# A change to a kernel

A Trainium2 kernel in raw Bass. Each change is traced through the code before it is run; then its result is given, and at the end why.

## The inputs

From the reference program:

~~~python
D_MODEL = 1024
BATCH = 1
SEQ = 256
DEPTH = 2
HEAD_DIM = 64
N_Q_HEADS = 8
N_KV_HEADS = 2
GQA_GROUP = N_Q_HEADS // N_KV_HEADS
WINDOW = 128
ROPE_THETA = 10000.0
RET_HEADS = 4
RET_QK_DIM = 128
RET_V_DIM = 2 * RET_QK_DIM
RET_CHUNK = 128
RET_THETA = 10000.0
D_FF = 4 * D_MODEL
EPS = 1e-6
ATT_Q = N_Q_HEADS * HEAD_DIM
ATT_KV = N_KV_HEADS * HEAD_DIM
RET_QK = RET_HEADS * RET_QK_DIM
RET_V = RET_HEADS * RET_V_DIM
SPLIT_SIZES = (ATT_Q, ATT_KV, ATT_KV, RET_QK, RET_QK, RET_V, RET_V, D_MODEL, D_MODEL)
W_IN = sum(SPLIT_SIZES)
SPLIT_POINTS = tuple(int(v) for v in np.cumsum(SPLIT_SIZES)[:-1])
ATT_WIDTH = D_MODEL // 2
HEAD_DIM_2 = 128
ATT_HEADS = ATT_WIDTH // HEAD_DIM_2
ROT_DIM = HEAD_DIM_2 // 4
ROPE_THETA_2 = 500000.0
MOBA_BLOCK = 256
MOBA_TOPK = 3
Q_CHUNK = 128
POOL_WIDTH = D_MODEL // 2
POOL_WINDOWS = (2, 4, 8, 16)
POOL_GROUPS = len(POOL_WINDOWS)
POOL_GROUP_W = POOL_WIDTH // POOL_GROUPS
EVEN_IN = 4 * ATT_WIDTH + 2 * POOL_WIDTH
S5_STATE = 64
def setup_inputs(seed=0):
    out = dict(first_inputs(seed))
    for name, value in second_inputs(seed + 1).items():
        if name != "x":
            out[name + "_2"] = value
    return out
def setup_inputs(seed=0):
    import zlib
    import numpy as np
    out = dict(_drawn_inputs(seed))
    spreads = {}
    factors = {'o_lam_re_2': 8.0,
     'o_b_re_2': 2.979,
     'o_b_im_2': 3.315,
     'o_c_re_2': 2.919,
     'o_c_im_2': 3.127,
     'o_glu_b_2': 8.0,
     'o_ln_b_2': 8.0}
    for name, (base, spread) in spreads.items():
        noise = np.random.default_rng([zlib.crc32(name.encode()), seed]).standard_normal(out[name].shape)
        drawn = base * np.exp(spread * noise) if base else spread * noise
        out[name] = jnp.asarray(drawn.astype(out[name].dtype))
    for name, factor in factors.items():
        out[name] = (out[name] * factor).astype(out[name].dtype)
    return out
~~~

## The kernel

This version passes the check below. Parts that the changes do not touch are left out, as marked.

~~~python
from contextlib import ExitStack
import concourse.bass as bass
import numpy as np
from concourse import mybir
F32 = mybir.dt.float32
F32R = mybir.dt.float32r
ALU = mybir.AluOpType
ACT = mybir.ActivationFunctionType
AX_X = mybir.AxisListType.X
P = 128
D = 1024
SEQ = 256
DEPTH = 2
T = SEQ // P
KD = D // P
COLS = 512
KP = 4
EPS = 1e-6
FF = 4 * D
F_GROUPS = FF // COLS
HEAD = 64
Q_HEADS = 8
KV_HEADS = 2
PAIRS = Q_HEADS // 2
RET_HEADS = 4
RET_QK = 128
RET_V = 256
ATT2_HEADS = 4
ROT2 = 32
POOL_WINDOWS = (2, 4, 8, 16)
POOL_PAD = 16
# ... lines 32 to 34 left out
CONV_K = 31
PE_CONV = 2
CHUNK = 11
CHUNKS = -(-PE_CONV * CONV_K // CHUNK)
HALF = 4
TWO_PI = 6.2831850
TO_TURNS = float(np.float32(1.0 / (2.0 * np.pi)))
ROUND = 12582912.0
NEG = -1e30
RQ, RK, AQ, AKV, RV0, RV1, RG0, RG1, GA0, GA1, GB0, GB1 = range(12)
W_IN_START = (768, 1280, 0, 512, 1792, 2304, 2816, 3328, 3840, 4352, 4864, 5376)
W_IN_GROUPS = len(W_IN_START)
AKV_WIDTH = 256
PIECE_A = 2 * W_IN_GROUPS
PIECE_B = PIECE_A + 2
PIECE_O = PIECE_B + 4
PIECE_MLP = PIECE_O + 4
UP_PIECE = [PIECE_MLP] + [PIECE_MLP + 4 * f - 2 for f in range(1, F_GROUPS)]
DOWN_PIECE = [PIECE_MLP + 4 + 4 * f for f in range(F_GROUPS - 1)] + [PIECE_MLP + 4 * F_GROUPS - 2]
ARENA = 19968
PIECES = PIECE_MLP + 4 * F_GROUPS
USE_YA = W_IN_GROUPS
USE_YB = USE_YA + 2
USE_O = USE_YB + 2
USE_UP = USE_O + 2
USES = USE_UP + F_GROUPS
E_PIECE = DEPTH * PIECES
E_OUT_PIECE = E_PIECE + 12
O_PIECE = E_OUT_PIECE + 4
GLU_PIECE = O_PIECE + 10
PW_PIECE = GLU_PIECE + 2
O_OUT_PIECE = PW_PIECE + 1
ALL_PIECES = O_OUT_PIECE + 4
E_USE = DEPTH * USES
E_OUT_USE = E_USE + 6
O_USE = E_OUT_USE + 2
GLU_USE = O_USE + 5
PW_USE = GLU_USE + 2
O_OUT_USE = PW_USE + 1
SU, CA, CB, GC, GD = range(5)
O_START = (0, 1024, 1536, 512, 2048)
NORMS = 2 * DEPTH + 5
POOL_PIECES = (O_OUT_PIECE, O_OUT_PIECE + 1)
RAW_RING = 2
SPLIT_RING = 3
AHEAD = 2
V_MIX, V_MLP, V_PRE, V_LRE, V_LIM, V_PSC, V_D, V_GLUB, V_LNG, V_LNB, V_ROWS = (
    0, 16, 32, 48, 64, 80, 84, 88, 96, 100, 104)
KEPT_TABLES = ("ident", "minus_half", "odd_group_row", "odd_group_state")
# ... lines 84 to 88 left out
    def by_tile(a):
        return np.concatenate([a[t * P:(t + 1) * P] for t in range(T)], axis=1)
# ... lines 91 to 104 left out
    before = np.where(part[None, :] > part[:, None], 0.0, NEG)
# ... lines 106 to 110 left out
    first = np.arange(POOL_PAD)
# ... lines 112 to 116 left out
    at, where = 0, {}
# ... lines 118 to 122 left out
def build_program(nc, ins, consts, where, out):
    ctx = ExitStack()
    with ctx:
        def sb(name, shape, dt=F32):
            return ctx.enter_context(nc.sbuf_tensor(name, shape, dt))
        def sem(name):
            return ctx.enter_context(nc.semaphore(name))
        const = sb("const", [P, consts.shape[1]])
        def tab(name):
            a, b = where[name]
            return const[:, a:b]
        ident = tab("ident")
        FIRST_TABLES = where[KEPT_TABLES[-1]][1]
        conv_diag = const[:, FIRST_TABLES:FIRST_TABLES + 2 * CHUNK * P].rearrange("p (k c) -> p k c", c=P)
        raw = sb("raw", [P, RAW_RING, KP, COLS])
        w_hi = sb("w_hi", [P, SPLIT_RING, KP, COLS], F32R)
        w_lo = sb("w_lo", [P, SPLIT_RING, KP, COLS], F32R)
# ... lines 140 to 144 left out
        uT_hi = sb("uT_hi", [P, KD, SEQ], F32R)
        uT_lo = sb("uT_lo", [P, KD, SEQ], F32R)
# ... lines 147 to 186 left out
        def area(start, *shape):
            n = int(np.prod(shape))
            assert start + n <= ARENA, (start, shape)
            v = arena[:, start:start + n]
            if len(shape) == 2:
                return v.rearrange("p (a b) -> p a b", a=shape[0])
            if len(shape) == 3:
                return v.rearrange("p (a b c) -> p a b c", a=shape[0], b=shape[1])
            return v
# ... lines 196 to 219 left out
        PW = POOL_PAD + SEQ
# ... lines 221 to 242 left out
        g_post = [area(10240, D), area(0, D)]
# ... lines 244 to 251 left out
        CW = CONV_K - 1 + SEQ
# ... lines 253 to 257 left out
        bank = ctx.enter_context(nc.psum_tensor("bank", [P, 8, 512], F32))
        OUT = [bank[:, 0, :], bank[:, 1, :]]
        TURN = [bank[:, i, :] for i in (3, 4, 6, 7)]
        ROWS_T = [bank[:, i, :] for i in (6, 7, 3, 4)]
        ACC = [[bank[:, 2, :], bank[:, 3, :]], [bank[:, 4, :], bank[:, 5, :]]]
# ... lines 263 to 270 left out
        gpost_landed = [sem(f"gpost_landed{i}") for i in range(DEPTH)]
# ... lines 272 to 274 left out
        hi_ready = sem("hi_ready")
        lo_ready = sem("lo_ready")
# ... lines 277 to 289 left out
        turned_hi = sem("turned_hi")
        turned_lo = sem("turned_lo")
# ... lines 292 to 374 left out
        states_ready = sem("states_ready")
# ... lines 376 to 384 left out
            def __init__(self, eng, s):
                self.eng, self.sem, self.n = eng, s, 0
            def mark(self, ins):
                self.n += 1
                ins.then_inc(self.sem, 1)
            def settle(self):
                self.eng.wait_ge(self.sem, self.n)
            def link(self, ins):
                self.mark(ins)
                self.settle()
        def w_in_piece(l, g, half):
            n = AKV_WIDTH if g == AKV else COLS
            w = ins["w_in"][l].rearrange("(k p) n -> p k n", p=P)
            return w[:, half * KP:half * KP + KP, W_IN_START[g]:W_IN_START[g] + n]
        def square_piece(w, c, half):
            return w.rearrange("(k p) n -> p k n", p=P)[:, half * KP:half * KP + KP, c * COLS:(c + 1) * COLS]
# ... lines 401 to 415 left out
        def stat_count(n, t):
            return T * (n if n <= 2 * DEPTH else n - 1) + t + 1
        def piece_split(eng, p):
            if p in POOL_PIECES:
                eng.wait_ge(lo_pool_ready, POOL_PIECES.index(p) + 1)
            else:
                eng.wait_ge(lo_ready, p + 1 - sum(i < p for i in POOL_PIECES))
        def whole(eng, n, t):
            if t == 0:
                eng.wait_ge(out0_done, n + 1)
            else:
                eng.wait_ge(piece_used, last_piece(n) + 1)
# ... lines 428 to 473 left out
        def _(sp):
            for t in range(T):
                sp.dma_start(x[:, t, :], ins["x"][0, t * P:(t + 1) * P, :]).then_inc(x_landed[t], 16)
            n = [0]
            def small_inputs():
                def vector_rows(at, v):
                    v = v.rearrange("(r c) -> r c", c=P)
                    sp.dma_start(rows[at:at + v.shape[0], :], v).then_inc(rows_landed, 16)
                vector_rows(V_MLP, ins["g_mlp"].rearrange("l d -> (l d)"))
                vector_rows(V_PRE, ins["pre_norm_g_2"].rearrange("l d -> (l d)"))
# ... lines 484 to 490 left out
                sp.dma_start(conv_rows[0:CONV_K * HALF, :],
                             ins["o_dw_2"].rearrange("a k (j c) -> (a k j) c", c=P)).then_inc(rows_landed, 16)
                sp.dma_start(log_dt[:, :], ins["o_log_dt_2"].rearrange("a (s g) -> (a s) g", g=2)).then_inc(ldt_landed, 16)
                sp.dma_start(sink[:, :, :].rearrange("p l h -> p (l h)"),
                             ins["sinks"].rearrange("l h -> (l h)").partition_broadcast(P)).then_inc(sink_landed, 16)
            def load(piece):
                if n[0] == RAW_RING:
                    small_inputs()
                if n[0] == 2 * RAW_RING:
                    sp.dma_start(const[:, FIRST_TABLES:], consts[:, FIRST_TABLES:]).then_inc(const_landed, 16)
                slot = n[0] % RAW_RING
                if n[0] >= RAW_RING:
                    piece_split(sp, n[0] - RAW_RING)
                sp.dma_start(raw[:, slot, :, 0:piece.shape[2]], piece).then_inc(raw_landed[slot], 16)
                n[0] += 1
            for l in range(DEPTH):
# ... lines 507 to 515 left out
                for f in range(-2, F_GROUPS):
                    if l == DEPTH - 1 and f == 0:
                        for t in range(T):
                            sp.wait_ge(out_free[t], l * USES + USE_UP)
                        sp.dma_start(g_final, ins["g_final"].partition_broadcast(P)).then_inc(gfinal_landed, 16)
                        for b, w in enumerate(("o_b_re_2", "o_b_im_2")):
                            sp.dma_start(b_in[:, b, :, :], ins[w][0].rearrange("(s g) p i -> (g p) s i", g=2)).then_inc(s5_landed, 16)
                        for b, w in enumerate(("o_c_re_2", "o_c_im_2")):
                            sp.dma_start(c_in[:, b, :, :], ins[w][0].rearrange("(j g) o p -> (g o) j p", g=8)).then_inc(s5_landed, 16)
                    if f >= 0:
                        for c in range(2):
# ... lines 527 to 531 left out
            for g in range(6):
                for half in range(2):
                    load(square_piece(ins["e_w_in_2"][0], (0, 1, 2, 4, 5, 3)[g], half))
                if g == 0:
                    sp.wait_ge(piece_used, E_PIECE)
                    sp.dma_start(pool_w[:, :, :], ins["e_pool_w_2"][0].rearrange("g c d -> c g d")).then_inc(poolw_landed, 16)
            for c in range(2):
                for half in (1, 0):
                    load(square_piece(ins["e_w_out_2"][0], c, half))
            sp.wait_ge(pv2_done, 2)
            sp.dma_start(g_post[0], ins["post_norm_g_2"][0].partition_broadcast(P)).then_inc(gpost_landed[0], 16)
            for g in range(5):
                for half in range(2):
                    load(square_piece(ins["o_w_in_2"][0], O_START[g] // COLS, half))
            for c in range(2):
                load(square_piece(ins["o_glu_w_2"][0], c, 0))
            load(square_piece(ins["o_pw_2"][0], 0, 0))
            for c in range(2):
                for half in range(2):
                    load(square_piece(ins["o_w_out_2"][0], c, half))
            assert n[0] == ALL_PIECES
            sp.wait_ge(states_ready, HALF)
            sp.dma_start(g_post[1], ins["post_norm_g_2"][1].partition_broadcast(P)).then_inc(gpost_landed[1], 16)
            for t in range(T):
                sp.wait_ge(x_final, t + 1)
                sp.dma_start(out[0, t * P:(t + 1) * P, :], x[:, t, :]).then_inc(stored, 16)
            sp.wait_ge(stored, 16 * T)
        @block.tensor
        def _(pe):
            def piece_ready(p):
                piece_split(pe, p)
            def out_ready(n, t):
                if n > 0:
                    pe.wait_ge(out_free[t], n)
            def three(dst, a_hi, a_lo, b_hi, b_lo, start, stop, shared=False):
                pe.matmul(dst, a_hi, b_hi, start=start, stop=False, skip_group_check=shared)
                pe.matmul(dst, a_hi, b_lo, start=False, stop=False, skip_group_check=shared)
                return pe.matmul(dst, a_lo, b_hi, start=False, stop=stop, skip_group_check=shared)
            def tokens_out(n, p0, pieces, in_hi, in_lo, width=COLS, turn=None, halves=(0, 1), rows_ready=None):
                for i in range(pieces):
                    p = p0 + i
                    piece_ready(p)
                    if rows_ready is not None:
                        pe.wait_ge(cat_lo, rows_ready[i])
                    s = p % SPLIT_RING
                    for t in range(T):
                        if i == 0:
                            out_ready(n, t)
                        for kk in range(KP):
                            k = halves[i] * KP + kk
                            if turn is not None and t == 0 and k % 2 == 0:
                                pe.wait_ge(turned_lo, 4 * turn + k // 2 + 1)
                            at = slice(t * P, (t + 1) * P)
                            last = three(OUT[t][:, 0:width], in_hi[:, k, at], in_lo[:, k, at],
                                         w_hi[:, s, kk, 0:width], w_lo[:, s, kk, 0:width],
                                         start=(i == 0 and kk == 0), stop=(i == pieces - 1 and kk == KP - 1))
                        if t == 0 and i == pieces - 1:
                            last.then_inc(out0_done, 1)
                    last.then_inc(piece_used, 1)
            def features_out(n, p0, pieces, in_hi, in_lo, turn=None, after=None):
                for i in range(pieces):
                    p = p0 + i
                    piece_ready(p)
                    s = p % SPLIT_RING
                    for j in range(HALF):
                        if i == 0 and j % 2 == 0:
                            out_ready(n, j // 2)
                        for kk in range(KP):
                            k = i * KP + kk
                            if turn is not None and j == 0 and k % 2 == 0:
                                pe.wait_ge(turned_lo, 4 * turn + k // 2 + 1)
                            at = slice(j * P, (j + 1) * P)
                            last = three(OUT[j // 2][:, (j % 2) * SEQ:(j % 2 + 1) * SEQ],
                                         w_hi[:, s, kk, at], w_lo[:, s, kk, at], in_hi[:, k, :], in_lo[:, k, :],
                                         start=(k == 0 and j % 2 == 0), stop=(k == pieces * KP - 1), shared=True)
                        if j == 1 and i == pieces - 1:
                            last.then_inc(out0_done, 1)
                    last.then_inc(piece_used, 1)
                    if after is not None:
                        after(i)
            def turn_rows(src, ready, need):
                for i in range(4):
                    for k in (2 * i, 2 * i + 1):
                        for t in range(T):
                            if k % 2 == 0:
                                pe.wait_ge(ready(t), need(t, i))
                            c = (k % 2) * SEQ + t * P
                            last = pe.transpose(ROWS_T[i][:, c:c + P], src[:, t, k * P:(k + 1) * P], ident)
                    last.then_inc(turned, 1)
            pe.wait_ge(ident_landed, 16)
            pe.wait_ge(mix_landed, 16)
            pe.transpose(bank[:, 5, 0:V_MLP], rows[0:V_MLP, :], ident[0:V_MLP, 0:V_MLP]).then_inc(vec_turned, 1)
            def turn_vectors():
                pe.wait_ge(rows_landed, 16 * 10)
                pe.wait_ge(vec_ready, 1)
                pe.transpose(bank[:, 5, 0:V_ROWS], rows[0:V_ROWS, :], ident[0:V_ROWS, 0:V_ROWS]).then_inc(vec_turned, 1)
                pe.transpose(bank[:, 2, 0:CONV_K * HALF], conv_rows[0:CONV_K * HALF, :],
                             ident[0:CONV_K * HALF, 0:CONV_K * HALF]).then_inc(vec_turned, 1)
                pe.wait_ge(dt_spread, 1)
                pe.transpose(bank[:, 4, 0:S5_TILES], dt_rows[:, :, :].rearrange("s g p -> s (g p)"),
                             ident[0:S5_TILES, 0:S5_TILES]).then_inc(vec_turned, 1)
            def window(l, g):
                if l == 0 and g == 1:
# ... lines 635 to 734 left out
            def mlp_up(l, f):
                features_out(l * USES + USE_UP + f, l * PIECES + UP_PIECE[f], 2, hT_hi, hT_lo,
                             turn=4 * l + 3 if f == 0 else None)
            def mlp_down(l, f):
                pe.wait_ge(up_lo, 2 * (l * F_GROUPS + f + 1))
                for c in range(2):
                    p = l * PIECES + DOWN_PIECE[f] + c
                    piece_ready(p)
                    s = p % SPLIT_RING
                    for t in range(T):
                        for j in range(HALF):
                            k = (f % 2) * HALF + j
                            at = slice(t * P, (t + 1) * P)
                            last = three(ACC[t][c], uT_hi[:, k, at], uT_lo[:, k, at], w_hi[:, s, j, :], w_lo[:, s, j, :],
                                         start=(f == 0 and j == 0), stop=(f == F_GROUPS - 1 and j == HALF - 1))
                    last.then_inc(piece_used, 1)
            for l in range(DEPTH):
                if l == 0:
                    turn_rows(x, lambda t: x_landed[t], lambda t, i: 16)
                else:
                    turn_rows(x, lambda t: x_mlp, lambda t, i: 4 * (l - 1) + 2 * (i // 2) + t + 1)
                for g in range(W_IN_GROUPS):
                    tokens_out(l * USES + g, l * PIECES + 2 * g, 2, hT_hi, hT_lo,
                               width=AKV_WIDTH if g == AKV else COLS, turn=4 * l if g == 0 else None)
                    window(l, g)
                pe.wait_ge(oT_lo, PAIRS * (l + 1))
# ... lines 761 to 771 left out
                mlp_up(l, 0)
                mlp_up(l, 1)
                for f in range(F_GROUPS):
                    mlp_down(l, f)
                    if f + 2 < F_GROUPS:
                        mlp_up(l, f + 2)
            turn_rows(h, lambda t: h_ready, lambda t, i: t + 1)
            for g in range(3):
                tokens_out(E_USE + g, E_PIECE + 2 * g, 2, hT_hi, hT_lo, turn=4 * DEPTH if g == 0 else None)
            pe.wait_ge(rope2_done, 2 * T)
            for i in range(4):
                for j in (2 * i, 2 * i + 1):
                    for t in range(T):
# ... lines 785 to 808 left out
            def values2():
                pe.wait_ge(probs2T_act, 2)
                pe.wait_ge(probs2T_dve, 2)
                for hd in range(ATT2_HEADS):
                    dst = TURN[hd // 2][:, (hd % 2) * SEQ:(hd % 2 + 1) * SEQ]
                    v_at = slice(hd * P, (hd + 1) * P)
                    pe.matmul(dst[:, 0:P], zv[:, 0, v_at], probs2T[:, hd, 0:P], start=True, stop=True)
                    pe.matmul(dst[:, P:SEQ], zv[:, 0, v_at], probs2T[:, hd, P:2 * P], start=True, stop=False)
                    last = pe.matmul(dst[:, P:SEQ], zv[:, 1, v_at], probs2T[:, hd, 2 * P:3 * P], start=False, stop=True)
                    if hd % 2:
                        last.then_inc(pv2_done, 1)
# ... lines 820 to 826 left out
                                        b_pad[:, b, 4 * j:4 * j + 4, :].rearrange("p s i -> p (s i)"), ident)
                last.then_inc(s5_turned, 1)
            for b in range(2):
                for j in range(HALF):
                    last = pe.transpose(bank[:, 6 + b, j * P:(j + 1) * P], c_pad[:, b, j, :], ident)
                last.then_inc(s5_turned, 1)
            pe.wait_ge(s5_mats, 3)
            turn_rows(h, lambda t: h_ready, lambda t, i: T + t + 1)
            def drive(j):
                if j == 0:
                    pe.wait_ge(s5_mats, 5)
                    for t in range(2):
                        pe.wait_ge(out_free[t], O_USE + SU + 1)
                else:
                    pe.wait_ge(drive_read, j)
                for q in range(4):
                    rows_q = slice(32 * q, 32 * q + 32)
                    for b in range(2):
                        last = pe.matmul(bank[:, 4 + q, b * SEQ:(b + 1) * SEQ], b_mat[rows_q, b, j, :], su[rows_q, j, :],
                                         start=True, stop=True)
                last.then_inc(drive_done, 1)
            def outputs(j):
                pe.wait_ge(states_ready, j + 1)
                if j:
                    pe.wait_ge(y_ready, j)
                for q in range(4):
                    dst = bank[32 * q:32 * q + 32, 2, 0:SEQ]
                    parts = (s5_x[j % 2][0], s5_o[1], s5_o[0], s5_x[j % 2][1])
                    for i, m in enumerate((0, 1, 2, 2)):
                        last = pe.matmul(dst, c_mat[:, m, j, 32 * q:32 * q + 32], parts[i][:, q, :],
                                         start=(i == 0), stop=(i == 3))
                last.then_inc(y_done, 1)
            def convolve(n0, n1):
                pe.wait_ge(conv_gated, 1)
                for n in range(n0, n1):
                    j, k = divmod(n, CONV_K)
                    chunk, i = divmod(n, CHUNK)
                    if i == 0 or n == n0:
                        pe.wait_ge(conv_diag_ready, chunk + 1)
                    mm = pe.matmul(bank[:, 3, j * SEQ:(j + 1) * SEQ], conv_diag[:, (chunk % 2) * CHUNK + i, :],
                                   conv_in[:, j, k:k + SEQ], start=(n == 0), stop=(k == CONV_K - 1), skip_group_check=True)
                    if i == CHUNK - 1 or n == PE_CONV * CONV_K - 1:
                        mm.then_inc(conv_used, 1)
            features_out(O_USE + SU, O_PIECE + 2 * SU, 2, hT_hi, hT_lo, turn=4 * DEPTH + 1)
            features_out(O_USE + CA, O_PIECE + 2 * CA, 2, hT_hi, hT_lo, after=lambda i: drive(0) if i == 0 else None)
# ... lines 872 to 900 left out
        def _(act):
            order = Order(act, act_order)
            copy = ACT.Copy
            def split(p):
                if p >= ALL_PIECES:
                    return
                n = AKV_WIDTH if p < DEPTH * PIECES and p % PIECES in (2 * AKV, 2 * AKV + 1) else COLS
                act.wait_ge(raw_landed[p % RAW_RING], 16 * (p // RAW_RING + 1))
                if p >= SPLIT_RING:
                    act.wait_ge(piece_used, p - SPLIT_RING + 1)
                act.activation(w_hi[:, p % SPLIT_RING, :, 0:n], raw[:, p % RAW_RING, :, 0:n], copy).then_inc(hi_ready, 1)
            def step(p):
                split(p + AHEAD)
            def evacuate(n, dst, func=copy, scale=None):
                for t in range(2):
                    whole(act, n, t)
                    d = dst(t)
                    act.activation(d, OUT[t][:, 0:int(np.prod(d.shape[1:]))] if len(d.shape) == 2 else
                                   OUT[t].rearrange("p (a b) -> p a b", b=d.shape[2]),
                                   func, scale=1.0 if scale is None else scale(t)).then_inc(out_free[t], 1)
            def squares(n, t, c):
                act.activation(h[:, t, c * COLS:(c + 1) * COLS], x[:, t, c * COLS:(c + 1) * COLS], ACT.Square,
                               accum_out=ssq[:, n, t, c:c + 1]).then_inc(sq_done[t], 1)
            def turn_hi(ph, gain=None, scale=1.0):
                for i in range(4):
                    act.wait_ge(turned, 4 * ph + i + 1)
                    if gain is None:
                        last = act.activation(hT_hi[:, 2 * i:2 * i + 2, :].rearrange("p k t -> p (k t)"), ROWS_T[i], copy, scale=scale)
                    else:
                        for k in (2 * i, 2 * i + 1):
                            last = act.activation(hT_hi[:, k, :], ROWS_T[i][:, (k % 2) * SEQ:(k % 2 + 1) * SEQ], copy,
                                                  scale=vec[:, gain + k:gain + k + 1])
                    last.then_inc(turned_hi, 1)
            act.dma_start(const[:, 0:FIRST_TABLES], consts[:, 0:FIRST_TABLES]).then_inc(ident_landed, 16)
            act.dma_start(rows[V_MIX:V_MLP, :], ins["g_mix"].rearrange("l (r c) -> (l r) c", c=P)).then_inc(mix_landed, 16)
            act.wait_ge(vec_turned, 1)
            act.activation(vec[:, 0:V_MLP], bank[:, 5, 0:V_MLP], copy).then_inc(vec_ready, 1)
            act.wait_ge(vec_ready, 1)
            split(0)
            turn_hi(0, gain=V_MIX)
            split(1)
            for t in range(T):
                act.wait_ge(x_landed[t], 16)
                for c in range(2):
                    squares(0, t, c)
            def vectors_turned():
                act.wait_ge(vec_turned, 4)
                act.activation(vec[:, V_MLP:], bank[:, 5, V_MLP:V_ROWS], copy).then_inc(vec_ready, 1)
                act.activation(conv_w[:, :, :].rearrange("p k j -> p (k j)"), bank[:, 2, 0:CONV_K * HALF], copy).then_inc(vec_ready, 1)
                act.activation(s5_dt[:, :], bank[:, 4, 0:S5_TILES], ACT.Exp).then_inc(vec_ready, 1)
                act.wait_ge(vec_ready, 4)
            def window(l, g):
# ... lines 953 to 975 left out
                if 7 <= g < 7 + PAIRS:
                    i = g - 7
                    act.wait_ge(pv_done, l * PAIRS + i + 1)
                    act.activation(uT_hi[:, i, :], bank[:, 3, 0:SEQ], copy).then_inc(oT_hi, 1)
                if 5 <= g < 5 + PAIRS:
                    n = l * PAIRS + g - 5
# ... lines 982 to 995 left out
            def group_out(l, g):
                n = l * USES + g
                def full(t):
                    return rstd[:, 2 * l, t:t + 1]
                def half(t):
                    return half_rstd[:, l, t:t + 1]
# ... lines 1002 to 1013 left out
                elif g in (RG0, RG1):
                    for t in range(T):
                        whole(act, n, t)
                        act.activation(rg_tanh[:, t, :], OUT[t], ACT.Tanh, scale=half(t)).then_inc(tanh_ready, 1)
                elif g in (GA0, GA1):
                    evacuate(n, lambda t: z_ga[:, t, (g - GA0) * COLS:(g - GA0 + 1) * COLS], ACT.Tanh, scale=half)
                else:
                    evacuate(n, lambda t: z_gb[:, t, (g - GB0) * COLS:(g - GB0 + 1) * COLS], ACT.Tanh, scale=half)
            def mlp_square(l, f):
                n = l * USES + USE_UP + f
                for b in range(2):
# ... lines 1025 to 1028 left out
                    if m >= 2:
                        act.wait_ge(up_lo, m - 1)
                    act.activation(relu_buf[:, b, :], OUT[b], ACT.Relu).then_inc(out_free[b], 1)
                    act.wait_ge(out_free[b], n + 1)
                    k = (f % 2) * HALF + 2 * b
# ... lines 1034 to 1115 left out
            def cat_upper(ready, count, dst, src):
                act.wait_ge(ready, count)
                act.activation(dst, src, copy).then_inc(cat_hi, 1)
# ... lines 1119 to 1124 left out
            def post_squares(norm, n, piece, late=()):
                for c in range(2):
                    for i in (2 * c, 2 * c + 1):
                        if piece + i + AHEAD not in late:
                            step(piece + i)
                    for t in range(T):
                        whole(act, n + c, t)
                        act.activation(sq_junk[:, 2 * t + c, :], OUT[t], ACT.Square,
                                       accum_out=ssq[:, norm, t, c:c + 1]).then_inc(sq_done[t], 1)
# ... lines 1134 to 1163 left out
            def conv_diagonals(chunk):
                act.wait_ge(conv_used, chunk - 1)
                for i in range(CHUNK):
                    j, k = divmod(chunk * CHUNK + i, CONV_K)
                    if j < PE_CONV:
                        last = act.activation(conv_diag[:, (chunk % 2) * CHUNK + i, :], ident, copy, scale=conv_w[:, k, j:j + 1])
                last.then_inc(conv_diag_ready, 1)
            def y_upper(j):
                act.wait_ge(y_ready, j + 1)
                act.activation(hT_hi[:, j, :], y_ssm[:, j, :], copy).then_inc(cat_hi, 1)
# ... lines 1174 to 1186 left out
            def glu_gate():
                for b in range(2):
                    whole(act, GLU_USE + 1, b)
                    for j in (2 * b, 2 * b + 1):
                        last = act.activation(glu_s[:, j, :], OUT[b][:, (j % 2) * SEQ:(j % 2 + 1) * SEQ], ACT.Sigmoid,
                                              bias=vec[:, V_GLUB + HALF + j:V_GLUB + HALF + j + 1])
                    last.then_inc(out_free[b], 1)
# ... lines 1194 to 1211 left out
        def _(dve):
            order = Order(dve, dve_order)
            def split(p):
                if p >= ALL_PIECES or p in POOL_PIECES:
                    return
                n = AKV_WIDTH if p < DEPTH * PIECES and p % PIECES in (2 * AKV, 2 * AKV + 1) else COLS
                s = p % SPLIT_RING
                dve.wait_ge(hi_ready, p + 1)
                dve.tensor_tensor(w_lo[:, s, :, 0:n], raw[:, p % RAW_RING, :, 0:n], w_hi[:, s, :, 0:n].bitcast(F32),
                                  ALU.subtract).then_inc(lo_ready, 1)
            def step(p):
                split(p + AHEAD)
            def row_mean(n, t):
                dve.wait_ge(sq_done[t], 2 * n + 2)
                at = mean[:, n, t:t + 1]
                order.link(dve.tensor_tensor(at, ssq[:, n, t, 0:1], ssq[:, n, t, 1:2], ALU.add))
                dve.tensor_scalar(at, at, 1.0 / D, EPS, ALU.mult, ALU.add).then_inc(mean_ready, 1)
            def row_scale(n, t):
                row_mean(n, t)
                dve.wait_ge(rstd_ready, stat_count(n, t))
            def norm(n):
                for t in range(T):
                    row_scale(n, t)
                    dve.tensor_scalar(h[:, t, :], x[:, t, :], rstd[:, n, t:t + 1], None, ALU.mult).then_inc(h_ready, 1)
            def turn_lo(ph, gain=None, scale=1.0):
                for i in range(4):
                    dve.wait_ge(turned_hi, 4 * ph + i + 1)
                    for k in (2 * i, 2 * i + 1):
                        last = dve.scalar_tensor_tensor(
                            out=hT_lo[:, k, :], in0=ROWS_T[i][:, (k % 2) * SEQ:(k % 2 + 1) * SEQ],
                            scalar=scale if gain is None else vec[:, gain + k:gain + k + 1],
                            in1=hT_hi[:, k, :].bitcast(F32), op0=ALU.mult, op1=ALU.subtract)
                    last.then_inc(turned_lo, 1)
            dve.wait_ge(vec_ready, 1)
            split(0)
            turn_lo(0, gain=V_MIX)
            split(1)
            dve.wait_ge(ldt_landed, 16)
            dve.tensor_copy(dt_rows[:, :, :], log_dt[:, :].unsqueeze(2).broadcast_to([S5_TILES, 2, S5_STATE]))\
               .then_inc(dt_spread, 1)
            def softmax(l, i):
                n = l * PAIRS + i
# ... lines 1254 to 1278 left out
            def retention_out(l, t):
                dve.wait_ge(ret_sq, 2 * l + t + 1)
                dve.tensor_scalar(ret_ms[:, t, :], ret_ss[:, t, :], 4.0 / RET_V, 4.0 * EPS, ALU.mult, ALU.add).then_inc(ret_mean, 1)
                dve.wait_ge(ret_scale, 2 * l + t + 1)
                for hd in range(RET_HEADS):
                    at = slice(hd * RET_V, (hd + 1) * RET_V)
                    src = bank[:, ((6, 7), (2, 5))[t][hd // 2], (hd % 2) * RET_V:(hd % 2 + 1) * RET_V]
                    last = dve.scalar_tensor_tensor(out=h[:, t, at], in0=src, scalar=ret_rstd[:, t, hd:hd + 1],
                                                    in1=z_rg[:, t, at], op0=ALU.mult, op1=ALU.mult)
                last.then_inc(r_ready, 1)
# ... lines 1289 to 1322 left out
            def gated(c, z, n):
                for t in range(T):
                    whole(dve, n, t)
                    at = slice(c * COLS, (c + 1) * COLS)
                    dve.scalar_tensor_tensor(out=z[:, t, at], in0=z[:, t, at], scalar=1.0, in1=OUT[t],
                                             op0=ALU.add, op1=ALU.mult).then_inc(out_free[t], 1)
            def mlp_square(l, f):
                n = l * USES + USE_UP + f
                for b in range(2):
                    m = 2 * (l * F_GROUPS + f) + b
                    dve.wait_ge(out_free[b], n + 1)
                    order.link(dve.tensor_tensor(sq_buf[:, b, :], relu_buf[:, b, :], relu_buf[:, b, :], ALU.mult))
                    dve.wait_ge(up_hi, m + 1)
                    k = (f % 2) * HALF + 2 * b
                    dve.tensor_tensor(uT_lo[:, k:k + 2, :].rearrange("p k t -> p (k t)"), sq_buf[:, b, :],
                                      uT_hi[:, k:k + 2, :].bitcast(F32).rearrange("p k t -> p (k t)"), ALU.subtract)\
                       .then_inc(up_lo, 1)
# ... lines 1340 to 1475 left out
            for hd in range(2, 4):
                dve.wait_ge(probs2_turned, hd + 1)
                dve.tensor_copy(probs2T[:, hd, :], TURN[hd][:, 0:384]).then_inc(probs2T_dve, 1)
            def cat_lower(count, dst, hi, src):
                dve.wait_ge(cat_hi, count)
                dve.tensor_tensor(dst, src, hi.bitcast(F32), ALU.subtract).then_inc(cat_lo, 1)
            for b in range(2):
                dve.wait_ge(pool_done, b + 1)
# ... lines 1484 to 1495 left out
                dve.wait_ge(pv2_done, 2)
                dve.wait_ge(out_free[b], E_USE + 6)
                dve.tensor_tensor(mix_tmp[:, 2 * b:2 * b + 2, :].rearrange("p k t -> p (k t)"), TURN[b],
                                  gate_a[:, 2 * b:2 * b + 2, :].rearrange("p k t -> p (k t)"), ALU.mult).then_inc(cat_tmp_ready, 1)
            for i in (0, 1):
                cat_lower(2 + i + 1, uT_lo[:, 2 * i:2 * i + 2, :], uT_hi[:, 2 * i:2 * i + 2, :], mix_tmp[:, 2 * i:2 * i + 2, :])
            def post_norm(n, i, use, piece, ready, late=()):
                dve.wait_ge(gpost_landed[i], 16)
                for c in range(2):
                    for k in (2 * c, 2 * c + 1):
                        if piece + k + AHEAD not in late:
                            step(piece + k)
                    at = slice(c * COLS, (c + 1) * COLS)
                    for t in range(T):
                        dve.wait_ge(sq_done[t], 2 * n + c + 1)
                        dve.tensor_tensor(h[:, t, at], OUT[t], g_post[i][:, at], ALU.mult).then_inc(out_free[t], 1)
                        if c == 0:
                            continue
                        row_scale(n, t)
                        dve.wait_ge(out_free[t], use + 2)
                        dve.scalar_tensor_tensor(out=x[:, t, :], in0=h[:, t, :], scalar=rstd[:, n, t:t + 1], in1=x[:, t, :],
                                                 op0=ALU.mult, op1=ALU.add).then_inc(ready, 1)
            post_norm(2 * DEPTH + 2, 0, E_OUT_USE, E_OUT_PIECE, post_ready)
            norm(2 * DEPTH + 3)
# ... lines 1520 to 1524 left out
            def gate_conv():
                for b in range(2):
                    dve.wait_ge(out_free[b], O_USE + CB + 1)
                c_at = conv_in[:, :, CONV_K - 1:CW]
                dve.tensor_tensor(c_at, c_at, gate_d[:, :, :], ALU.mult).then_inc(conv_gated, 1)
# ... lines 1530 to 1545 left out
            def scan(j):
                for q in range(4):
                    decay = s5_small[:, 2, 4 * j + q:4 * j + q + 1].broadcast_to([P, SEQ])
                    for v in s5_x[j % 2]:
                        last = dve.tensor_tensor_scan(v[:, q, :], decay, v[:, q, :], 0.0, ALU.mult, ALU.add)
                last.then_inc(scans_done, 1)
            def convolve(k0, k1):
                blocks = HALF - PE_CONV
                for k in range(k0, k1):
# ... lines 1555 to 1571 left out
            def outputs(j):
                dve.wait_ge(y_done, j + 1)
                dve.scalar_tensor_tensor(out=y_ssm[:, j, :], in0=su[:, j, :], scalar=vec[:, V_D + j:V_D + j + 1],
                                         in1=bank[:, 2, 0:SEQ], op0=ALU.mult, op1=ALU.add).then_inc(y_ready, 1)
# ... lines 1576 to 1644 left out
            def inverse_root(dst, src, n, done):
                pool.tensor_tensor(dst, src, tab("minus_half")[:, 0:n], ALU.pow).then_inc(done, 1)
            def row_scale(n):
                for t in range(T):
                    pool.wait_ge(mean_ready, stat_count(n, t))
                    if n == 2 * DEPTH:
                        inverse_root(rstd[:, n:n + 2, t], mean[:, n:n + 2, t], 2, rstd_ready)
                    else:
                        inverse_root(rstd[:, n, t:t + 1], mean[:, n, t:t + 1], 1, rstd_ready)
            def turns_left(v):
                order.link(pool.tensor_scalar(s5_tmp, v, ROUND, -ROUND, ALU.add, ALU.add))
                order.link(pool.tensor_tensor(v, v, s5_tmp, ALU.subtract))
# ... lines 1657 to 1731 left out
            def conv_diagonals():
                pool.wait_ge(scores2_read, ATT2_HEADS)
                for chunk in range(2):
                    at = slice(chunk * CHUNK, (chunk + 1) * CHUNK)
                    pool.tensor_tensor(conv_diag[:, at, :], ident.unsqueeze(1).broadcast_to([P, CHUNK, P]),
                                       conv_w[:, at, 0].unsqueeze(2).broadcast_to([P, CHUNK, P]), ALU.mult)\
                        .then_inc(conv_diag_ready, 1)
# ... lines 1739 to 1789 left out
OUT_SHAPE = (1, SEQ, D)
def kernel(**inputs):
# ... lines 1792 to 1794 left out
    arrays, ins = {}, {}
    for name in inputs:
        a = np.ascontiguousarray(inputs[name])
        arrays[f"in_{name}"] = a
        ins[name] = nc.dram_tensor(f"in_{name}", a.shape, mybir.dt.from_np(a.dtype), kind="ExternalInput").ap()
    tables, where = shape_constants()
    arrays["shape_tables"] = tables
    consts = nc.dram_tensor("shape_tables", tables.shape, F32, kind="ExternalInput").ap()
    out = nc.dram_tensor("out_0", OUT_SHAPE, F32, kind="ExternalOutput").ap()
# ... lines 1804 to 1807 left out
~~~

## The check

Each version is built for the chip and then run in the instruction-level simulator with its race detector on. The run must end, and the outputs must be finite and agree with the reference within bounds. A version can fail by a data race, a semaphore race, a deadlock, NaN or inf, wrong values, a read of memory that it has not written, or a refusal by the build. The simulator fills memory that was never written with NaN and refuses most reads of bytes that still belong to an earlier tile.

## Change 1, to the kernel above

~~~diff
--- before.py
+++ after.py
@@ -549,9 +549,10 @@
             for c in range(2):
                 for half in range(2):
                     load(square_piece(ins["o_w_out_2"][0], c, half))
+                if c == 0:
+                    sp.wait_ge(states_ready, HALF)
+                    sp.dma_start(g_post[1], ins["post_norm_g_2"][1].partition_broadcast(P)).then_inc(gpost_landed[1], 16)
             assert n[0] == ALL_PIECES
-            sp.wait_ge(states_ready, HALF)
-            sp.dma_start(g_post[1], ins["post_norm_g_2"][1].partition_broadcast(P)).then_inc(gpost_landed[1], 16)
             for t in range(T):
                 sp.wait_ge(x_final, t + 1)
                 sp.dma_start(out[0, t * P:(t + 1) * P, :], x[:, t, :]).then_inc(stored, 16)
@@ -563,10 +564,32 @@
             def out_ready(n, t):
                 if n > 0:
                     pe.wait_ge(out_free[t], n)
-            def three(dst, a_hi, a_lo, b_hi, b_lo, start, stop, shared=False):
-                pe.matmul(dst, a_hi, b_hi, start=start, stop=False, skip_group_check=shared)
-                pe.matmul(dst, a_hi, b_lo, start=False, stop=False, skip_group_check=shared)
-                return pe.matmul(dst, a_lo, b_hi, start=False, stop=stop, skip_group_check=shared)
+            def products(parts, start, stop, shared=False, rows_hi=None, rows_lo=None):
+                for i, (dst, a_hi, a_lo, b_hi, b_lo, rows_moving) in enumerate(parts):
+                    first, last_one = start and i == 0, stop and i == len(parts) - 1
+                    if rows_hi is not None:
+                        rows_hi(i)
+                    pe.matmul(dst, a_hi, b_hi, start=first, stop=False, skip_group_check=shared)
+                    if rows_lo is None:
+                        pe.matmul(dst, a_hi, b_lo, start=False, stop=False, skip_group_check=shared)
+                        mm = pe.matmul(dst, a_lo, b_hi, start=False, stop=last_one, skip_group_check=shared)
+                    elif rows_moving:
+                        pe.matmul(dst, a_lo, b_hi, start=False, stop=False, skip_group_check=shared)
+                    else:
+                        pe.matmul(dst, a_hi, b_lo, start=False, stop=False, skip_group_check=shared)
+                if rows_lo is not None:
+                    for i, (dst, a_hi, a_lo, b_hi, b_lo, rows_moving) in enumerate(parts):
+                        rows_lo(i)
+                        last_one = stop and i == len(parts) - 1
+                        if rows_moving:
+                            mm = pe.matmul(dst, a_hi, b_lo, start=False, stop=last_one, skip_group_check=shared)
+                        else:
+                            mm = pe.matmul(dst, a_lo, b_hi, start=False, stop=last_one, skip_group_check=shared)
+                return mm
+            def rows_turned(turn, k0):
+                def wait(ready):
+                    return lambda i: pe.wait_ge(ready, 4 * turn + (k0 + i) // 2 + 1) if i % 2 == 0 else None
+                return {"rows_hi": wait(turned_hi), "rows_lo": wait(turned_lo)}
             def tokens_out(n, p0, pieces, in_hi, in_lo, width=COLS, turn=None, halves=(0, 1), rows_ready=None):
                 for i in range(pieces):
                     p = p0 + i
@@ -577,14 +600,12 @@
                     for t in range(T):
                         if i == 0:
                             out_ready(n, t)
-                        for kk in range(KP):
-                            k = halves[i] * KP + kk
-                            if turn is not None and t == 0 and k % 2 == 0:
-                                pe.wait_ge(turned_lo, 4 * turn + k // 2 + 1)
-                            at = slice(t * P, (t + 1) * P)
-                            last = three(OUT[t][:, 0:width], in_hi[:, k, at], in_lo[:, k, at],
-                                         w_hi[:, s, kk, 0:width], w_lo[:, s, kk, 0:width],
-                                         start=(i == 0 and kk == 0), stop=(i == pieces - 1 and kk == KP - 1))
+                        at = slice(t * P, (t + 1) * P)
+                        k0 = halves[i] * KP
+                        parts = [(OUT[t][:, 0:width], in_hi[:, k0 + kk, at], in_lo[:, k0 + kk, at],
+                                  w_hi[:, s, kk, 0:width], w_lo[:, s, kk, 0:width], False) for kk in range(KP)]
+                        waits = rows_turned(turn, k0) if turn is not None and t == 0 else {}
+                        last = products(parts, i == 0, i == pieces - 1, **waits)
                         if t == 0 and i == pieces - 1:
                             last.then_inc(out0_done, 1)
                     last.then_inc(piece_used, 1)
@@ -596,19 +617,20 @@
                     for j in range(HALF):
                         if i == 0 and j % 2 == 0:
                             out_ready(n, j // 2)
-                        for kk in range(KP):
-                            k = i * KP + kk
-                            if turn is not None and j == 0 and k % 2 == 0:
-                                pe.wait_ge(turned_lo, 4 * turn + k // 2 + 1)
-                            at = slice(j * P, (j + 1) * P)
-                            last = three(OUT[j // 2][:, (j % 2) * SEQ:(j % 2 + 1) * SEQ],
-                                         w_hi[:, s, kk, at], w_lo[:, s, kk, at], in_hi[:, k, :], in_lo[:, k, :],
-                                         start=(k == 0 and j % 2 == 0), stop=(k == pieces * KP - 1), shared=True)
+                        at = slice(j * P, (j + 1) * P)
+                        dst = OUT[j // 2][:, (j % 2) * SEQ:(j % 2 + 1) * SEQ]
+                        parts = [(dst, w_hi[:, s, kk, at], w_lo[:, s, kk, at], in_hi[:, i * KP + kk, :],
+                                  in_lo[:, i * KP + kk, :], True) for kk in range(KP)]
+                        waits = rows_turned(turn, i * KP) if turn is not None and j == 0 else {}
+                        last = products(parts, i == 0 and j % 2 == 0, i == pieces - 1, shared=True, **waits)
                         if j == 1 and i == pieces - 1:
                             last.then_inc(out0_done, 1)
                     last.then_inc(piece_used, 1)
                     if after is not None:
                         after(i)
+            def keep_clock(b, n):
+                for _ in range(n):
+                    pe.matmul(bank[:, b, 0:P], ident, ident, start=True, stop=True)
             def turn_rows(src, ready, need):
                 for i in range(4):
                     for k in (2 * i, 2 * i + 1):
@@ -619,6 +641,7 @@
                             last = pe.transpose(ROWS_T[i][:, c:c + P], src[:, t, k * P:(k + 1) * P], ident)
                     last.then_inc(turned, 1)
             pe.wait_ge(ident_landed, 16)
+            keep_clock(2, 5)
             pe.wait_ge(mix_landed, 16)
             pe.transpose(bank[:, 5, 0:V_MLP], rows[0:V_MLP, :], ident[0:V_MLP, 0:V_MLP]).then_inc(vec_turned, 1)
             def turn_vectors():
@@ -742,15 +765,16 @@
                     piece_ready(p)
                     s = p % SPLIT_RING
                     for t in range(T):
-                        for j in range(HALF):
-                            k = (f % 2) * HALF + j
-                            at = slice(t * P, (t + 1) * P)
-                            last = three(ACC[t][c], uT_hi[:, k, at], uT_lo[:, k, at], w_hi[:, s, j, :], w_lo[:, s, j, :],
-                                         start=(f == 0 and j == 0), stop=(f == F_GROUPS - 1 and j == HALF - 1))
+                        at = slice(t * P, (t + 1) * P)
+                        k0 = (f % 2) * HALF
+                        parts = [(ACC[t][c], uT_hi[:, k0 + j, at], uT_lo[:, k0 + j, at], w_hi[:, s, j, :], w_lo[:, s, j, :], False)
+                                 for j in range(HALF)]
+                        last = products(parts, f == 0, f == F_GROUPS - 1)
                     last.then_inc(piece_used, 1)
             for l in range(DEPTH):
                 if l == 0:
                     turn_rows(x, lambda t: x_landed[t], lambda t, i: 16)
+                    keep_clock(2, 14)
                 else:
                     turn_rows(x, lambda t: x_mlp, lambda t, i: 4 * (l - 1) + 2 * (i // 2) + t + 1)
                 for g in range(W_IN_GROUPS):
@@ -775,6 +799,7 @@
                     mlp_down(l, f)
                     if f + 2 < F_GROUPS:
                         mlp_up(l, f + 2)
+            keep_clock(6, 24)
             turn_rows(h, lambda t: h_ready, lambda t, i: t + 1)
             for g in range(3):
                 tokens_out(E_USE + g, E_PIECE + 2 * g, 2, hT_hi, hT_lo, turn=4 * DEPTH if g == 0 else None)
@@ -830,6 +855,7 @@
                 for j in range(HALF):
                     last = pe.transpose(bank[:, 6 + b, j * P:(j + 1) * P], c_pad[:, b, j, :], ident)
                 last.then_inc(s5_turned, 1)
+            keep_clock(3, 20)
             pe.wait_ge(s5_mats, 3)
             turn_rows(h, lambda t: h_ready, lambda t, i: T + t + 1)
             def drive(j):
@@ -921,8 +947,8 @@
             def squares(n, t, c):
                 act.activation(h[:, t, c * COLS:(c + 1) * COLS], x[:, t, c * COLS:(c + 1) * COLS], ACT.Square,
                                accum_out=ssq[:, n, t, c:c + 1]).then_inc(sq_done[t], 1)
-            def turn_hi(ph, gain=None, scale=1.0):
-                for i in range(4):
+            def turn_hi(ph, gain=None, scale=1.0, banks=range(4)):
+                for i in banks:
                     act.wait_ge(turned, 4 * ph + i + 1)
                     if gain is None:
                         last = act.activation(hT_hi[:, 2 * i:2 * i + 2, :].rearrange("p k t -> p (k t)"), ROWS_T[i], copy, scale=scale)
@@ -936,8 +962,9 @@
             act.wait_ge(vec_turned, 1)
             act.activation(vec[:, 0:V_MLP], bank[:, 5, 0:V_MLP], copy).then_inc(vec_ready, 1)
             act.wait_ge(vec_ready, 1)
+            turn_hi(0, gain=V_MIX, banks=range(2))
             split(0)
-            turn_hi(0, gain=V_MIX)
+            turn_hi(0, gain=V_MIX, banks=range(2, 4))
             split(1)
             for t in range(T):
                 act.wait_ge(x_landed[t], 16)
@@ -1233,8 +1260,8 @@
                 for t in range(T):
                     row_scale(n, t)
                     dve.tensor_scalar(h[:, t, :], x[:, t, :], rstd[:, n, t:t + 1], None, ALU.mult).then_inc(h_ready, 1)
-            def turn_lo(ph, gain=None, scale=1.0):
-                for i in range(4):
+            def turn_lo(ph, gain=None, scale=1.0, banks=range(4)):
+                for i in banks:
                     dve.wait_ge(turned_hi, 4 * ph + i + 1)
                     for k in (2 * i, 2 * i + 1):
                         last = dve.scalar_tensor_tensor(
@@ -1243,8 +1270,9 @@
                             in1=hT_hi[:, k, :].bitcast(F32), op0=ALU.mult, op1=ALU.subtract)
                     last.then_inc(turned_lo, 1)
             dve.wait_ge(vec_ready, 1)
+            turn_lo(0, gain=V_MIX, banks=range(2))
             split(0)
-            turn_lo(0, gain=V_MIX)
+            turn_lo(0, gain=V_MIX, banks=range(2, 4))
             split(1)
             dve.wait_ge(ldt_landed, 16)
             dve.tensor_copy(dt_rows[:, :, :], log_dt[:, :].unsqueeze(2).broadcast_to([S5_TILES, 2, S5_STATE]))\
@@ -1499,12 +1527,17 @@
                                   gate_a[:, 2 * b:2 * b + 2, :].rearrange("p k t -> p (k t)"), ALU.mult).then_inc(cat_tmp_ready, 1)
             for i in (0, 1):
                 cat_lower(2 + i + 1, uT_lo[:, 2 * i:2 * i + 2, :], uT_hi[:, 2 * i:2 * i + 2, :], mix_tmp[:, 2 * i:2 * i + 2, :])
+            def step_unless(p, late):
+                if p + AHEAD not in late:
+                    step(p)
             def post_norm(n, i, use, piece, ready, late=()):
-                dve.wait_ge(gpost_landed[i], 16)
                 for c in range(2):
-                    for k in (2 * c, 2 * c + 1):
-                        if piece + k + AHEAD not in late:
-                            step(piece + k)
+                    step_unless(piece + 2 * c, late)
+                    if c == 0:
+                        dve.wait_ge(gpost_landed[i], 16)
+                    else:
+                        step_unless(piece + 1, late)
+                        step_unless(piece + 3, late)
                     at = slice(c * COLS, (c + 1) * COLS)
                     for t in range(T):
                         dve.wait_ge(sq_done[t], 2 * n + c + 1)
~~~

### Trace

1. Hunks in order.
 - SP: the `g_post[1]` load and its `states_ready` wait move between the two `o_w_out_2` columns.
 - PE: `three` becomes `products` plus `rows_turned`; under `turn`, `turned_hi` gates the hi products and `turned_lo` the lo products, with the lo products run last.
 - PE: `tokens_out`, `features_out` and `mlp_down` use `products` (banks 0, 1 and 2 to 5).
 - PE: `keep_clock(b, n)` is added: bank 2 (5 and 14 times), bank 6 (24), bank 3 (20).
 - ACT: `turn_hi` gains `banks`; `split(0)` moves between banks 0-1 and 2-3.
 - DVE: `turn_lo` is treated the same way.
 - DVE: `post_norm` gets a later `gpost_landed` wait and a new order of `step` calls, which touches `w_lo`, `raw`, `hi_ready` and `lo_ready`.

2. SP move. Can the wait on `states_ready >= HALF` starve its own producer? It now sits after the loads of O_OUT_PIECE and +1. The states come from `drive`, which needs pieces O_PIECE.. and earlier, all loaded before. GLU and PW pieces are also loaded already. The wait that protects the arena area of `g_post[1]` goes with the DMA. `post_norm` still waits on `gpost_landed[1] >= 16`, so nothing is lost here.

3. `products` without waits: for each part hi·hi, hi·lo, lo·hi in the order of `three`. `first = start and i == 0`, `last_one = stop and i == len(parts)-1`. For `mlp_down`, f=0 starts at j=0 and f=7 stops at j=3, as before. For `features_out`, i=0, j=0 and j=2 start; j=1 and j=3 find cleared bits and overwrite, as in the Trainium skill's PSUM page: a matmul without the first flag overwrites where the bit is clear. Start occurs once per bank, closed.

4. `products` with waits. For tokens, `rows_moving` is False: a is the activation. First pass: a_hi·b_hi, a_hi·b_lo need only hT_hi and the weights; second pass a_lo·b_hi needs hT_lo. For features, a is the weight, b the activation: first pass a_hi·b_hi and a_lo·b_hi, second a_hi·b_lo with b_lo = hT_lo. So each operand is gated. Values: turn=0, k0=0: i=0 waits 1, i=2 waits 2; k0=4: (4+0)//2+1=3, then 4. `turned_hi` and `turned_lo` are incremented once per bank index, two k each, so the counts agree. t=1 or j>0 follow after all waits in PE order.

5. First `keep_clock(2, 5)`: `ident` has landed by `pe.wait_ge(ident_landed, 16)`. Bank 2 has no printed earlier user. `keep_clock(2, 14)` comes before any printed reader of bank 2. The output is [128,128] fp32, 512 bytes, inside one bank. Both operands are F32, legal as in the transposes with `ident`.

6. `keep_clock(6, 24)`: bank 6 is ROWS_T[0]. The last reader before it is turn phase 3 of layer 1 (ACT hi, DVE lo); `mlp_up(1, 0)` waited on `turned_lo` for `turn=4*l+3`, so both readers are finished. ACC is banks 2 to 5. The following `turn_rows` overwrites the bank on the same engine.

7. `keep_clock(3, 20)`: bank 3 is TURN[0], read by DVE into `mix_tmp`. Does the PE know that read is over? `cat_lo` waits in the output projection would order it, but lines 820 to 826 are left out, as is the destination bank of the `b_pad` transposes. This place stays undecided and is not counted.

8. Start-up split order. ACT: turn_hi banks 0-1, split(0), banks 2-3, split(1). DVE: turn_lo 0-1 waits `turned_hi` 1, 2; split(0) waits `hi_ready >= 1`; then 3, 4. The PE raises `turned` 1 to 4 without waiting for any split, and waits for piece 0 with `lo_ready >= 1`. The order is the same on both engines; no cycle.

9. `post_norm`, first call: piece = E_OUT_PIECE, call it E, late=(). Old order of `step`: E, E+1, then E+2, E+3, giving splits E+2, E+3, E+4, E+5. New: c=0 runs `step_unless(piece + 2 * c, late)` → split(E+2). c=1 runs first `piece + 2` → split(E+4), then `piece + 1` → split(E+3), then split(E+5). Is the low split out of order? Yes: E+4 comes before E+3.

10. Can DVE reach split(E+4) at all, or does it hang? It waits `hi_ready >= E+5`. ACT in `post_squares` splits E+2, E+3, squares c=0, then split(E+4), which needs `piece_used >= E+2` (both pieces of column 0) and raw piece E+4. SP loads E+4 after `piece_split(sp, E+2)`, that is `lo_ready >= E+3`, supplied by DVE split(E+2). So it proceeds, and no cycle arises there.

11. What does the swapped increment release? `lo_ready` only counts. After split(E+4), `lo_ready` = E+4. The PE's `piece_ready(E+3)` waits `lo_ready >= p + 1` = E+4 (no POOL_PIECES lie below). So this wait is met by the low half of piece E+4, while `w_lo` slot (E+3)%3 has not yet been written for E+3. The PE then reads `w_lo[:, s, ...]` for E+3 with nothing ordering it after DVE's `tensor_tensor` that writes that slot.

12. Is another wait covering it? For piece E+3 the PE waits `rows_ready` on `cat_lo`, earlier in DVE's stream, and `out_ready` only at i=0, met by the c=0 multiplies. Neither follows split(E+3). On the SP side, loading E+5 waits `piece_split(sp, E+3)`, the same value E+4; its DMA writes raw slot (E+5)%2 = (E+3)%2, which DVE split(E+3) is still to read. A second unordered pair.

13. Is it a semaphore race instead? All `lo_ready` increments here come from DVE in queue order, one after another, so the count is well ordered; only its meaning is wrong. The fault is an unordered access to `w_lo` and `raw`.

14. Weighing: steps 2 to 6 and 8 close, step 7 rests on unseen lines. Steps 11 and 12 hold on every schedule, since no wait orders split(E+3) against the PE read or the SP load. Wrong values would be a consequence if the race were not reported first. The forecast is a data race on `w_lo` / `raw` in the even block's output projection.

Verdict before the run: it fails with a data race (chance of passing: 4 in 100).

### Result

The version failed with a data race.

~~~text
RaceCondition: Single-core race (core 0)
WRITE(raw) without proper synchronization with prior op READ(raw) which is DVE instruction #620, but this WRITE is only synchronized with DVE instructions through #619. The current op is SDMA packets on HWDGE queue of SP (qSPDynamicHW) engines 0,1,2,3,4,5,6,7,8,9,10,11,12,13,14,15 (#171 on engine 0).
Prior Instruction I-9359 : DVE TensorTensor wait:S[hi_ready]>=148 out=[dt.float32r@w_lo_set:[[6144, 128], [1, 2048]]] in=[dt.float32@raw_set+2048:[[4096, 128], [1, 2048]], dt.float32@w_hi_set:[[6144, 128], [1, 2048]]] op=AluOpType.subtract  update:S[lo_ready]++1
Current Instruction I-380 :  SP DMACopy wait:S[lo_ready]>=148 out=[dt.float32@raw_set+2048:[[4096, 128], [512, 4], [1, 512]]] in=[dt.float32@in_o_w_in_2_set+1310720:[[2560, 128], [327680, 4], [1, 512]]] queue=qSPDynamicHW mode=Copy oob_is_err=True cce_op=AluOpType.bypass single_packet=False ant_dge_precooked=True  update:S[raw_landed1]+=16
~~~

## Trying a fix

Steps 9 to 12 found this. With E = 144, DVE #620 is the low split of piece 147. The SP write into raw slot 1 is piece 149, released at `lo_ready` 148 by piece 148's split, DVE #619. The repair restores ascending order; `post_norm` holds the only printed slip of this kind.

~~~diff
--- before.py
+++ after.py
@@ -1533,9 +1533,9 @@
             def post_norm(n, i, use, piece, ready, late=()):
                 for c in range(2):
-                    step_unless(piece + 2 * c, late)
+                    step_unless(piece + c, late)
                     if c == 0:
                         dve.wait_ge(gpost_landed[i], 16)
                     else:
-                        step_unless(piece + 1, late)
+                        step_unless(piece + 2, late)
                         step_unless(piece + 3, late)
                     at = slice(c * COLS, (c + 1) * COLS)
~~~

The splits become E+2, then E+3, E+4, E+5, so each `lo_ready` count names its own piece again. E+3 stays behind the column 0 multiplies; those need pieces E and E+1, ACT's squares and the `gpost_landed` wait, and neither the high splits before the squares nor the `g_post` load needs low split E+3, so no cycle arises. The step count is unchanged. What remains is `keep_clock(3, 20)` and the second call's `late`, both resting on left-out lines, and the moved `states_ready` wait. Chance of passing: 86 in 100.

The patched version passed the check.

The run confirms that splits in ascending order remove the reported race, and it met no cycle with split 147 behind the column 0 multiplies. The patch cures the fault and gives up no part of the change, the later `gpost_landed` wait included. The run tests all hunks together, so it proves neither `keep_clock(3, 20)` nor the moved SP load by itself; the patched version was not run on a chip. The forecast left `keep_clock(3, 20)` and the second call's `late` to left-out lines, and named the moved `states_ready` wait as open.

## Why change 1 failed

The rule comes from the code: `piece_split` reads a bare count as a piece number, which holds only while DVE splits in ascending order. Before the change, `for k in (2 * c, 2 * c + 1)` kept that order. A chip could be harmed: the Trainium skill's page on the architecture says that engines synchronize only through semaphores, so the DMA may overwrite `raw` during the read, and PE may read an old `w_lo` slot (not run).

The trace in hindsight. Steps 9 to 11 decided it, and step 12 named the pair that the message reports; the PE pair of step 11 was not reported. Step 12's remark on `rows_ready` rests on a left-out PE call, and step 7 left `keep_clock(3, 20)` undecided because of left-out lines. The patched version keeps that call, the moved SP load and the new `products`, so the simulator raised nothing against them; that settles nothing for a chip. The patched version has neither unordered pair of steps 11 and 12.

To carry over. When a change reorders work whose completion is a bare counter read as "item p is done", list the items in the new order and check, for every waiter on that counter, that its threshold cannot be reached before the item it stands for is done.
